# A change to a kernel

A Trainium2 kernel in raw Bass. Each change is traced through the code before it is run; then its result is given, and at the end why.

## The inputs

From the reference program:

~~~python
D_MODEL = 1024
BATCH = 1
SEQ = 512
DEPTH = 2
MLA_HEADS = 8
QK_NOPE_DIM = 64
QK_ROPE_DIM = 32
V_HEAD_DIM = 64
Q_LORA_RANK = 384
KV_LORA_RANK = 256
ROPE_THETA = 10000.0
Q_BLOCK = 128
MLA_WIDTH = MLA_HEADS * V_HEAD_DIM
POOL_WINDOWS = (2, 4, 8, 16)
POOL_GROUP_DIM = 64
POOL_WIDTH = len(POOL_WINDOWS) * POOL_GROUP_DIM
SG_HEADS = 4
SG_HEAD_DIM = 64
SG_WIDTH = SG_HEADS * SG_HEAD_DIM
SG_CHUNK = 128
D_MIX = MLA_WIDTH + POOL_WIDTH + SG_WIDTH
IN_COLS = Q_LORA_RANK + KV_LORA_RANK + QK_ROPE_DIM + POOL_WIDTH + 2 * SG_WIDTH
D_FF = -(-(8 * D_MODEL) // (3 * 256)) * 256
EPS = 1e-6
GRID_W = 64
CTX_LEN = 256
N_EVEN = (DEPTH + 1) // 2
N_ODD = DEPTH // 2
H_A = 4
DK_A = 128
DV_A = 128
H_B = 4
DK_B = 64
DV_B = 128
CONV_W = 3
CHUNK = 32
MIX_W = H_A * DV_A + H_B * DV_B
N_HEADS_C = 8
N_KV_C = 2
GROUP_C = N_HEADS_C // N_KV_C
HEAD_DIM = 128
AXIS_DIM = HEAD_DIM // 2
D_QKV_C = (N_HEADS_C + 2 * N_KV_C) * HEAD_DIM
D_FF_2 = ((8 * D_MODEL // 3 + 255) // 256) * 256
def setup_inputs(seed=0):
    out = dict(first_inputs(seed))
    for name, value in second_inputs(seed + 1).items():
        if name != "x":
            out[name + "_2"] = value
    return out
def setup_inputs(seed=0):
    import zlib
    import numpy as np
    out = dict(_drawn_inputs(seed))
    spreads = {}
    factors = {'q_norm': 8.0,
     'kv_norm': 6.834,
     'norm_g_2': 2.742,
     'hgrn_lb_2': 4.798,
     'ab_out_g_2': 8.0,
     'attn_qk_g_2': 8.0}
    for name, (base, spread) in spreads.items():
        noise = np.random.default_rng([zlib.crc32(name.encode()), seed]).standard_normal(out[name].shape)
        drawn = base * np.exp(spread * noise) if base else spread * noise
        out[name] = __import__('jax').numpy.asarray(drawn.astype(out[name].dtype))
    for name, factor in factors.items():
        out[name] = (out[name] * factor).astype(out[name].dtype)
    return out
~~~

## The kernel

This version passes the check below. Parts that the changes do not touch are left out, as marked.

~~~python
from contextlib import ExitStack, contextmanager
import numpy as np
import concourse.bass as bass
from concourse import mybir
F32 = mybir.dt.float32
F32R = mybir.dt.float32r
I32 = mybir.dt.int32
ALU = mybir.AluOpType
ACT = mybir.ActivationFunctionType
AX = mybir.AxisListType
P = 128
T = 512
# ... lines 13 to 24 left out
QUARTERS = (6, 6, 6, 4)
SLOT = 2048
# ... lines 27 to 31 left out
class Tally:
    def __init__(self, known):
        self.known, self.n, self.marks, self.bodies, self.loop = known, {}, {}, {}, {}
    def did(self, engine, *names):
        self.n[engine] = self.n.get(engine, 0) + 1
        self.also(engine, *names)
        return 1
    def also(self, engine, *names):
        where = self.loop.get(engine)
# ... lines 41 to 51 left out
    def now(self, engine):
        where = self.loop.get(engine)
        n = self.n.get(engine, 0)
# ... lines 55 to 59 left out
    def peeled(self, engine, name):
        start = self.n.get(engine, 0)
# ... lines 62 to 66 left out
    def turns(self, engine, handle, name, times, done=0):
        start = self.n.get(engine, 0)
# ... lines 69 to 72 left out
        body = self.n.get(engine, 0) - start
        self.bodies[engine, name] = (body, times)
        self.n[engine] = start + body * times
def tables():
# ... lines 77 to 114 left out
    place = np.zeros((P, 8, P))
    for j in range(8):
        place[32 * (j // 4) + j % 4, j, :] = 1.0
        place[64 + 32 * (j // 4) + j % 4, j, :] = 1.0
    cols["place"] = place.reshape(P, -1)
# ... lines 120 to 123 left out
            gates[8 * d + 4 + h, 64 + 32 * d + h] = 1.0
    cols["gates"] = gates
    at, parts = {}, []
    for name, a in cols.items():
        a = np.ascontiguousarray(a, np.float32)
        at[name] = (sum(x.shape[1] for x in parts), a.shape[1])
        parts.append(a)
    return np.concatenate(parts, axis=1), at
def build(nc, a, out, scratch, known):
    tally = Tally(known)
    did, at, now = tally.did, tally.at, tally.now
    ctx = ExitStack()
    with ctx:
        lowest = (nc.sbuf_base + 63) // 64 * 64
        top = nc.sbuf_base + nc.sbuf_bytes_remaining
        def size(shape):
            return 4 * int(np.prod(shape[1:]))
        def place(name, shape, dtype, offset):
            assert offset + size(shape) <= top, (name, offset, top)
            return nc.alloc_sbuf_tensor_at(name, list(shape), dtype, offset=offset)
        cursor = [lowest]
        def keep(name, shape, dtype=F32):
            t = place(name, shape, dtype, cursor[0])
            cursor[0] += (size(shape) + 31) // 32 * 32
            return t
        def lay(start, *wanted):
            made = []
            for name, shape, dtype in wanted:
                made.append(place(name, shape, dtype, start))
                start += (size(shape) + 63) // 64 * 64
            return (*made, start)
# ... lines 155 to 162 stand in the diff
        ncol, eps = keep("ncol", [P, 40]), keep("eps", [P, 1])
        ident, ones = keep("ident", [P, P]), keep("ones", [P, P])
        g_mix, g_ffn = keep("g_mix", [P, DEPTH, KD]), keep("g_ffn", [P, DEPTH, KD])
        g_q, g_kv = keep("g_q", [P, DEPTH, QL // P]), keep("g_kv", [P, DEPTH, KVL // P])
        g_pool, g_final = keep("g_pool", [P, DEPTH, 2]), keep("g_final", [P, KD])
        rope_cols = keep("rope_cols", [P, 4])
        mod, ada_b = keep("mod", [P, DEPTH, 6 * KD, 2]), keep("ada_b", [P, DEPTH, 6 * KD, 2])
        cvec = keep("cvec", [P, KD, 2])
        g_n = keep("g_n", [P, DEPTH, 4, KD])
        mcols = keep("mcols", [P, 4, 4, KD])
        lbe, lbs, lb, lb1 = keep("lbe", [P, 2, 3, HA]), keep("lbs", [P, 2, HA]), keep("lb", [P, 2, HA]), keep("lb1", [P, 2, HA])
        lbn = keep("lbn", [P, 2, HA])
        squared_x = keep("squared_x", [P, 2, 4])
        conv, g_ab, g_qk, gate_b = keep("conv", [P, 3, 4]), keep("g_ab", [P, KD]), keep("g_qk", [P, 2]), keep("gate_b", [16, 1])
        mlast = keep("mlast", [64, 1])
        dec = keep("dec", [P, 2, 4])
        mids, steps = keep("mids", [P, 2, T // CHUNK + 2]), keep("steps", [P, 4, TC // CHUNK])
        arena = (cursor[0] + 63) // 64 * 64
        trig, stage = lay(arena + size([P, 2, T]), ("trig", [P, T], F32))
        pool_edge, bsel, b_s, w_n, e = lay(arena, ("pool_edge", [P, 34], F32), ("bsel", [33, P], F32), ("b_s", [33, 2, P], F32), ("w_n", [P, 2, P], F32))
        assert e <= arena + size([P, 2, T])
        edges = pool_edge[:, 2:34].rearrange("p (k e t) -> p k e t", k=2, e=2)
        krope, end = lay(stage, ("krope", [P, T], F32))
        ug, vg, end = lay(end, ("ug", [P, 2, T], F32), ("vg", [P, 4, SGW], F32))
        latents = end
        cqH, cqL, ckH, ckL, end = lay(end, ("cqH", [P, 3, T], F32R), ("cqL", [P, 3, T], F32R),
                                      ("ckH", [P, 2, T], F32R), ("ckL", [P, 2, T], F32R))
        latq, latkv, vend = lay(end, ("latq", [P, 3, T], F32), ("latkv", [P, 2, T], F32))
        vtok, _ = lay(end, ("vtok", [P, 4, NH * VD], F32))
        pm, pt0, send = lay(vend, ("pm", [P, 4, T], F32), ("pt0", [P, 4, T], F32))
        pt1, _ = lay(latents, ("pt1", [P, 4, T], F32))
        pt = (pt0, pt1)
        prow, vstage = lay(vend, ("prow", [P, 2, T + 2 * PAD], F32))
        pw, pd, vr, _ = lay(vstage, ("pw", [P, 2, T + 2 * PAD], F32), ("pd", [P, 2, T], F32), ("vr", [P, 16], F32))
        vsq, _ = lay(vstage, ("vsq", [P, 4 * SGW], F32))
        qT, kend = lay(send, ("qT", [P, NH, T], F32))
# ... lines 199 to 205 stand in the diff
                                              ("carryA", [P, 2, HA, P], F32), ("carryB", [P, 2, 2, 2 * P], F32))
        run32, run128, see, hide, place_, gates, lasting2 = lay(
            lasting, ("run32", [P, T], F32), ("run128", [P, T], F32), ("see", [P, 2, P], F32), ("hide", [P, 2, P], F32),
            ("place", [P, 8, P], F32), ("gates", [P, P], F32))
        place_r, _ = lay(lasting2 - size([P, P]) - size([P, 8, P]), ("place_r", [P, 8, P], F32R))
        silu1, _ = lay(arena, ("silu1", [P, 2, T], F32))
        FH1, FL1, ctxend = lay(lasting2, ("FH1", [P, QUARTERS[0], T], F32R), ("FL1", [P, QUARTERS[0], T], F32R))
        cH, cL, ctxT1, _ = lay(lasting2, ("cH", [P, KD, TC], F32R), ("cL", [P, KD, TC], F32R), ("ctxT1", [P, KD, TC], F32))
        ctxin2, _ = lay(lasting2, ("ctxin2", [P, 2, D], F32))
        ctxin, _ = lay(stage + 76 * 1024, ("ctxin", [P, 2, D], F32))
        h_region = lowest + size([P, KD, T])
        adaw0, adaw1, acc, adaend = lay(lasting2 + 32 * 1024, ("adaw0", [P, KD // 2, 4 * P], F32), ("adaw1", [P, KD // 2, 4 * P], F32),
                                        ("acc", [P, 2, 2, 4 * P], F32))
        class Latent:
            def __init__(self):
                N = T
                self.n, self.N, self.sc = "t", N, N // P
                f = lambda name, *shape: (f"t_{name}", [P, *shape], F32)
                fr = lambda name, *shape: (f"t_{name}", [P, *shape], F32R)
                self.qa, self.ga, self.gb, s0, s1, self.va, self.vb, self.qb, self.kb, self.bg, last = lay(
                    lasting2, f("qa", HA, N), f("ga", HA, N), f("gb", HA, N), f("s0", HA, N), f("s1", HA, N), f("va", N // P, 4 * P),
                    f("vb", N // P, HA, P + 4), f("qb", 2, N), f("kb", 2, N), f("bg", N))
                self.s = (s0, s1)
                part = lasting2 + 3 * size([P, HA, N])
                whole = part + 2 * size([P, HA, N])
                self.braw, _ = lay(last, f("braw", HA, N + 2))
                self.ways, _ = lay(whole, f("both", 2, N // P, P))
                self.y, _ = lay(whole, f("y", KD, N))
                self.last, self.part = last, part
                self.five_at = last - size([P, 5, N])
                row = size([P, N])
                self.both = [lay(part + k * row, fr(x, N))[0] for k, x in ((0, "rb_both"), (1, "wi_both"))]
                inner = h_region + 14 * 1024
                self.states, logs = [], inner
                for z in range(2):
                    states, logs = lay(logs, f(f"states{z}", TC // CHUNK + 1, P))
                    self.states.append(states)
                self.logs, e = lay(logs, f("logs", 2, 2, N))
                self.first_logs, _ = lay(last, f("first_logs", 2, N))
                self.mids, self.steps = mids, steps
                assert e <= h_region + 2 * size([P, KD, T]), (e, h_region)
                self.colA, self.colW, self.colE, self.ktb, self.kw, cs0, cs1, self.dcol, e = lay(
                    inner, f("colA", N // P, 64), f("colW", N // P, 64), f("colE", N // P, 64), f("ktb", 2, N), f("kw", 2, 64),
# ... lines 249 to 256 stand in the diff
                return self.logs[:, h % 2, :, :] if h else self.first_logs
        class Pass:
            def __init__(self, n, N, start):
                self.n, self.N = n, N
                f = lambda name, *shape: (f"{n}_{name}", [P, *shape], F32)
                fr = lambda name, *shape: (f"{n}_{name}", [P, *shape], F32R)
                self.FH, self.FL, self.silu, e = lay(start, fr("FH", QUARTERS[0], N), fr("FL", QUARTERS[0], N), f("silu", 2, N))
                self.y2, _ = lay(adaend, f("y2", KD, N))
                assert e <= adaend
        class ContextPass:
            def __init__(self):
                N = TC
                self.n, self.N, self.sc, self.ch = "c", N, N // P, N // CHUNK
                f = lambda name, *shape: (f"c_{name}", [P, *shape], F32)
                fr = lambda name, *shape: (f"c_{name}", [P, *shape], F32R)
                self.qa, self.ga, self.gb, out, keys, self.qb, self.kb, values, e = lay(
                    ctxend, f("qa", HA, N), f("ga", HA, N), f("gb", HA, N), f("b0", HA, N), f("k0", HA, N), f("qb", 2, N), f("kb", 2, N),
                    f("va", N // P, 4 * P))
                self.va = values
                self.vb, self.bg, rows, = lay(e, f("vb", N // P, 4 * P), f("bg", N))
                self.b0, self.k0 = out, keys
                part = ctxend + 3 * size([P, HA, N])
                cs1, self.st1, _ = lay(part, f("cs1", N // P + 1, 2 * P), f("st1", N))
                self.ob, _ = lay(part + size([P, HA, N]), f("ob", HA, N))
                self.y, _ = lay(PT_.last, f("y", KD, N))
                assert e - size([P, N // P, 4 * P]) == ctxend + 24 * 1024
                self.rs, _ = lay(e - size([P, N // P, 4 * P]), f("rs", KD, N))
                self.b1, self.k1, states = lay(rows, f("b1", HA, N), f("k1", HA, N))
                self.states, self.e4, spare = lay(states, f("states", N // CHUNK, P), f("e4", N))
                self.braw, _ = lay(states, f("braw", HA, N + 2))
                *self.rows, r = lay(rows, *[f(x, N) for x in ("ig", "lf", "m", "bl", "ra", "rb", "wi", "wk", "em")])
                row = size([P, N])
                self.both = [lay(rows + k * row, fr(x, N))[0] for k, x in ((0, "rb_both"), (1, "wi_both"), (3, "em_both"))]
# ... lines 290 to 292 left out
                self.FH, self.FL, self.silu, e = lay(h_region, fr("FH", QUARTERS[0], N), fr("FL", QUARTERS[0], N), f("silu", 2, N))
                assert e <= h_region + 14 * 1024
                self.y2, _ = lay(PT_.last, f("y2", KD, N))
                self.nH, self.nL, _ = lay(lowest, fr("nH", KD, N), fr("nL", KD, N))
                self.kH, self.kL, e = lay(arena + size([P, 2, TC]) + size([P, 2, 2 * P]), fr("kH", KD, N), fr("kL", KD, N))
                assert e <= lasting2
        PT_ = Latent()
        PC = ContextPass()
        gained, _ = lay(ctxend + 24 * 1024, ("gained", [P, 4, T], F32))
        ctxT, _ = lay(PT_.part, ("ctxT", [P, KD, TC], F32))
        ra_wk, rb_em, _ = lay(arena, ("ra_wk", [P, T], F32), ("rb_em", [P, T], F32))
# ... lines 304 to 315 left out
        j_qH, _ = lay(j_end, ("j_qH", [P, NH, T], F32R))
        j_kH, c_kH, _ = lay(j_tail, ("j_kH", [P, 2, T], F32R), ("c_kH", [P, 2, TC], F32R))
        c_kL, _ = lay(arena, ("c_kL", [P, 2, TC], F32R))
        j_kL, _ = lay(lasting, ("j_kL", [P, 2, T], F32R))
        j_qL, _ = lay(lasting + size([P, 2, T]) + size([P, 4, 2 * P]), ("j_qL", [P, NH, T], F32R))
        five_rows = {"t": lay(PT_.five_at, ("t_five", [P, 5, T], F32))[0],
                     "m": lay(j_tail + size([P, 2, T]) + size([P, 2, TC]), ("m_five", [P, 5, T], F32))[0]}
        in_parts = lambda g: (j_qH[:, g, :], j_qL[:, g, :]) if g < NH else (j_kH[:, g - NH, :], j_kL[:, g - NH, :])
        PM = Pass("m", T, lasting)
        xin, _ = lay(latents, ("xin", [P, 4, D], F32))
        xtok, _ = lay(lasting + 28 * 1024, ("xtok", [P, 4, D], F32))
        gdiag, _ = lay(arena, ("gdiag", [P, KD, P], F32))
# ... lines 328 to 343 left out
        raw_loaded = [[sem(f"raw_loaded{b}_{part}") for part in range(2)] for b in range(2)]
# ... lines 345 to 353 left out
        def halves(name):
            return [(f"{name}.{part}{q}", n if part == "gu" else n // 3 * 2 if n == 6 else 2, SLOT if part == "gu" or n == 4 else 2 * n * P)
                    for q, n in enumerate(QUARTERS) for part in ("gu", "dn")]
        def columns_of(p):
            return [(f"{p}.ab", 12, SLOT), (f"{p}.ab12", 1, KD * P), (f"{p}.ab13", 4, SLOT)]
        first, size_of = {}, []
        names = []
        for l in range(DEPTH):
            names += [(f"b{l}.in", 6, SLOT), (f"b{l}.uq", 2, 1536), (f"b{l}.ukv", 1, SLOT), (f"b{l}.o", 4, SLOT)]
# ... lines 363 to 365 left out
        names += [("c.o", 4, SLOT), *columns_of("t"), *halves("c"), ("t.o", 4, SLOT)]
        latent = halves("t")
        names += [*latent[:-1], ("k.kv", 2, SLOT), latent[-1]]
        names += [("m.qkv", 6, SLOT), ("m.o", 4, SLOT)]
# ... lines 370 to 381 left out
        def come(c, part):
            return 16 * sum(n[part] for n in pieces_of[c % 2:c + 1:2])
        def parts(c):
            return (slice(0, cut_of[c]), slice(cut_of[c], size_of[c]))
        first_tile = [sum(QUARTERS[:q]) for q in range(len(QUARTERS) + 1)]
        first_unit = [sum(QUARTERS[:q]) + KD // 2 * q for q in range(len(QUARTERS))]
# ... lines 388 to 395 left out
        assert len(half_of) == 2 * len(modulations)
# ... lines 397 to 406 left out
        def shift(p, part):
            _, l, v = passes[p]
            return lambda k: mod[:, l, part * KD + k, v:v + 1]
# ... lines 410 to 418 left out
        def _(sp):
            def load(c, pieces):
                assert len(pieces) == sum(pieces_of[c])
                n = pieces_of[c][0]
                for part, some in enumerate((pieces[:n], pieces[n:])):
                    if c >= 2:
                        sp.wait_ge(weights_lo, 2 * (c - 2) + (1 if part == 0 and cut_of[c] <= cut_of[c - 2] else 2))
                    for dst, src in some:
                        sp.dma_start(dst, src).then_inc(raw_loaded[c % 2][part], 16)
            def columns(c, w, c0, cols=2 * P):
                view = slot(c, KD, cols)(raw)
                src = w[:, bass.ds(c0, cols)].rearrange("(k p) m -> p k m", p=P)
                return [(view[:, 2 * q:2 * q + 2, :], src[:, 2 * q:2 * q + 2, :]) for q in range(4)]
# ... lines 432 to 447 left out
            def feed_forward(n, w_g, g0, w_u, u0, w_d):
                for q, count in enumerate(QUARTERS):
                    for j in range(count):
                        t = first_tile[q] + j
                        c = first[f"{n}.gu{q}"] + j
                        view = raw[c % 2][:, :].rearrange("p (t k m) -> p t k m", t=2, k=KD)
                        pieces = []
                        for s, (w, at0) in enumerate(((w_g, g0), (w_u, u0))):
                            src = w[:, at0 + t * P:at0 + t * P + P].rearrange("(k p) m -> p k m", p=P)
                            pieces += [(view[:, s, 4 * i:4 * i + 4, :], src[:, 4 * i:4 * i + 4, :]) for i in range(2)]
# ... lines 458 to 461 left out
                    for c in range(first[f"{n}.dn{q}"], first[f"{n}.dn{q}"] + (4 if count == 6 else 2)):
                        cols = size_of[c] // count
                        o = (c - first[f"{n}.dn{q}"]) * cols
                        view = slot(c, count, cols)(raw)
                        src = w_d[first_tile[q] * P:first_tile[q + 1] * P, o:o + cols].rearrange("(k p) m -> p k m", p=P)
                        cuts = [count * i // 4 for i in range(5)]
                        load(c, [(view[:, cuts[i]:cuts[i + 1], :], src[:, cuts[i]:cuts[i + 1], :]) for i in range(4)])
# ... lines 469 to 501 left out
            def first_block_weights(l):
# ... lines 503 to 508 left out
                view = raw[(c + 2) % 2][:, :].rearrange("p (t k m) -> p t k m", t=2, k=KD)
                rows = w.rearrange("(k p) m -> p k m", p=P)
                r0 = QL + KVL
                load(c + 2, [(view[:, 0], rows[:, :, r0 - P:r0]), (view[:, 1, :, 0:96], rows[:, :, r0 - 64:r0 + 32]),
                             (view[:, 1, :, 96:112], rows[:, :, r0 + 16:r0 + 32]),
                             (view[:, 1, :, 112:128], rows[:, :, r0:r0 + 16])])
# ... lines 515 to 518 left out
                for n in range(2):
                    c = first[f"b{l}.uq"] + n
                    view = raw[c % 2][:, 0:1536].rearrange("p (k h m) -> p k h m", k=3, h=4)
                    src = a["w_uq"][l].rearrange("(k p) (h m) -> p k h m", p=P, h=NH)[:, :, 4 * n:4 * n + 4, :]
                    load(c, [(view[:, k, :, d:d + m], src[:, k, :, s0:s0 + m])
                             for k in range(3) for d, s0, m in ((0, 0, QK), (96, 80, 16), (112, 64, 16))])
                c = first[f"b{l}.ukv"]
                view = raw[c % 2][:, :].rearrange("p (t k h m) -> p t k h m", t=2, k=2, h=NH)
                src = a["w_ukv"][l].rearrange("(k p) (h t m) -> p t k h m", p=P, h=NH, t=2)
                load(c, [(view[:, t, k], src[:, t, k]) for t in range(2) for k in range(2)])
# ... lines 529 to 533 left out
            def column_weights(p):
# ... lines 535 to 538 left out
                view = slot(c + 12, KD, P)(raw)
                rows = w.rearrange("(k p) m -> p k m", p=P)
                load(c + 12, [(view[:, 4 * q:4 * q + 4, d:d + m], rows[:, 4 * q:4 * q + 4, s0:s0 + m])
# ... lines 542 to 570 left out
        def _(pool):
# ... lines 572 to 595 left out
            def low_parts(c0, c1):
                for c in range(c0, c1):
                    for part, cut in enumerate(parts(c)):
                        pool.wait_ge(weights_hi, 2 * c + part + 1)
                        nc.gpsimd.tensor_tensor(WL[c % 2][:, cut], raw[c % 2][:, cut], WH[c % 2][:, cut].bitcast(F32), ALU.subtract)\
# ... lines 601 to 616 left out
            for dst, name in ((run32[:, :], "run32f"), (run128[:, :], "run128f"), (see[:, 0, :], "see32f"), (see[:, 1, :], "see32b"),
                              (hide[:, 0, :], "hide128f"), (hide[:, 1, :], "hide128b"),
                              (place_[:, :, :].rearrange("p a b -> p (a b)"), "place"), (gates[:, :], "gates")):
# ... lines 620 to 646 left out
        def _(act):
# ... lines 648 to 650 left out
            def hi(c):
                if c >= CHUNKS:
                    return
                assert c == hi_made[0], (c, hi_made)
# ... lines 655 to 657 left out
                for part, cut in enumerate(parts(c)):
                    act.wait_ge(raw_loaded[c % 2][part], come(c, part))
                    nc.scalar.activation(WH[c % 2][:, cut], raw[c % 2][:, cut], ACT.Copy).then_inc(weights_hi, 1)
# ... lines 661 to 716 left out
            def feed_forward(n, silu=silu, N=T, between=iter(()), last=None):
                for q, count in enumerate(QUARTERS):
                    for j in range(count):
                        t = first_tile[q] + j
                        act.wait_ge(pe_done, at("pe", f"{n}.gate{t}"))
                        if t >= 2:
                            act.wait_ge(dve_done, at("dve", f"{n}.FL{t - 2}"))
                        nc.scalar.activation(silu[:, t % 2, :], G[2 * (t % 2)][:, 0:N], ACT.Silu).then_inc(act_done, did("act", f"{n}.silu{t}"))
                        hi(first[f"{n}.gu{q}"] + j + 2)
                        next(between, None)
                    for k in range(0, KD, 2):
                        if count == 6 or (k % 4 == 2 and not (last and k == 6)):
                            hi(first[f"{n}.dn{q}"] + (k // 2 if count == 6 else k // 4) + 2)
                        if count == 4 and last:
                            for j in EARLY[last[0]].get(k // 2, ()):
# ... lines 732 to 902 left out
            def context_recurrence():
# ... lines 904 to 937 left out
                act.wait_ge(dve_done, at("dve", "c.fr"))
# ... lines 939 to 1051 left out
            def latent_columns():
# ... lines 1053 to 1094 left out
                for d in range(2):
                    for j in range(HA):
# ... lines 1097 to 1100 left out
                        if d == 0 and j == 1:
                            act.wait_ge(dve_done, at("dve", "t.fr"))
# ... lines 1103 to 1118 left out
            def context_feed_forward(between):
                ps = PC
                for q, count in enumerate(QUARTERS):
                    for j in range(count):
                        t, bank = first_tile[q] + j, G[(first_unit[q] + j) % 2]
                        act.wait_ge(pe_done, at("pe", f"c.up{t}"))
                        if t >= 2:
                            act.wait_ge(dve_done, at("dve", f"c.FL{t - 2}"))
                        nc.scalar.activation(ps.silu[:, t % 2, :], bank[:, 0:TC], ACT.Silu).then_inc(act_done, did("act", f"c.silu{t}"))
# ... lines 1128 to 1306 left out
            def second_half(ps, x, between=iter(())):
# ... lines 1308 to 1310 left out
                feed_forward(n, ps.silu, N, between, (f"{n}.y2", lambda n, k: (ps.y2[:, k, :], lambda k: act.wait_ge(dve_done, at("dve", f"{n}.down3.{k}")))))
# ... lines 1312 to 1397 left out
        def _(dve):
# ... lines 1399 to 1480 left out
            def feed_forward(n, total, N=T, FH=FH, FL=FL, silu=silu, fresh=False, between=iter(()), last=None):
                for q, count in enumerate(QUARTERS):
                    for j in range(count):
                        t = first_tile[q] + j
                        dve.wait_ge(act_done, at("act", f"{n}.silu{t}"))
# ... lines 1486 to 1488 left out
                        V.tensor_tensor(FH[:, j, :], silu[:, t % 2, :], up, ALU.mult).then_inc(dve_done, did("dve", f"{n}.FH{t}"))
                        V.tensor_tensor(up, silu[:, t % 2, :], up, ALU.mult).then_inc(dve_done, did("dve", f"{n}.hf{t}"))
                        dve.wait_ge(dve_done, here())
                        V.tensor_tensor(FL[:, j, :], up, FH[:, j, :].bitcast(F32), ALU.subtract).then_inc(dve_done, did("dve", f"{n}.FL{t}"))
                        modulation(first[f"{n}.gu{q}"] + j)
                        next(between, None)
                    for k in range(KD):
                        if last and count == 4 and k == KD - 2:
                            for j in EARLY[last].get(KD // 2 - 1, ()):
# ... lines 1498 to 1510 left out
                        if k % 2:
                            if last and count == 4 and k < KD - 1:
                                for j in EARLY[last].get(k // 2, ()):
# ... lines 1514 to 1517 left out
            def first_mixing(l):
# ... lines 1519 to 1581 left out
                V.tensor_reduce(vr[:, :], vsq[:, :].rearrange("p (a m) -> p a m", m=64), AX.X, ALU.add).then_inc(dve_done, did("dve", f"{n}.vsum"))
# ... lines 1583 to 1619 left out
                def largest(s):
                    dve.wait_ge(pe_done, at("pe", f"{n}.sc{s}"))
                    dve.wait_ge(dve_done, here())
                    V.tensor_reduce(smx[:, s % 4, 0:1], SCORES[s % 4][:, :], AX.X, ALU.max).then_inc(dve_done, did("dve", f"{n}.mx{s}"))
# ... lines 1624 to 1704 left out
            def columns(p, parts):
                i, l, v = passes[p]
                dve.wait_ge(dve_done, here())
                for r in parts:
                    part = (1, 2, 4, 5)[r]
                    V.scalar_tensor_tensor(mcols[:, i, r, :], mod[:, l, part * KD:part * KD + KD, v], 1.0 if r % 2 == 0 else 0.0, g_n[:, l, r, :],
# ... lines 1711 to 1753 left out
            def context_recurrence():
# ... lines 1755 to 1764 left out
                own(V.tensor_copy(place_r[:, :, :].rearrange("p a b -> p (a b)"), place_[:, :, :].rearrange("p a b -> p (a b)")), "place")
# ... lines 1766 to 1841 left out
                own(V.tensor_copy(lf, S[0][64:128, 0:N]), "fr")
# ... lines 1843 to 1880 left out
                low, ss = rstd[:, 0:N], sq[:, 1, N:2 * N]
# ... lines 1882 to 1910 left out
                def out_b(z):
# ... lines 1912 to 1915 left out
                    own(V.tensor_scalar(low, M[0][:, N:2 * N], -1.0, None, ALU.mult), f"{m}.neg")
                    dve.wait_ge(dve_done, here())
                    own(V.tensor_tensor(low, low, S[1][:, N:2 * N], ALU.max), f"{m}.low")
                    dve.wait_ge(dve_done, here())
                    own(V.tensor_tensor(low, low, M[0][:, N:2 * N], ALU.max), f"{m}.low2")
                    dve.wait_ge(dve_done, here())
                    own(V.reciprocal(low, low), f"{m}.inv")
                    dve.wait_ge(dve_done, here())
                    if d == 0:
                        own(V.tensor_tensor(ps.ob[:, h, :], M[0][:, 0:N], low, ALU.mult), f"{m}.o")
                    else:
                        own(V.tensor_tensor(low, M[0][:, 0:N], low, ALU.mult), f"{m}.oo")
                        dve.wait_ge(dve_done, here())
                        own(V.tensor_tensor(ps.ob[:, h, :], ps.ob[:, h, :], low, ALU.add), f"{m}.o")
# ... lines 1930 to 2036 left out
            def fresh_normed(n, y, x):
                r, crossed, gained_sums, both = ncol[:, 0:4], S[1][:, 0:4], S[1][:, 4:8], ncol[:, 4:8]
                gy, gx, sh = gain(n, 1), gain(n, 2), shift(n, 3)
                def update(k):
                    V.scalar_tensor_tensor(ht[:, k % 2, :], y[:, k, :], gy(k), M[1][:, :], ALU.mult, ALU.mult).then_inc(dve_done, did("dve", f"{n}.d1.{k}"))
# ... lines 2042 to 2058 left out
                update(0)
                dve.wait_ge(act_done, at("act", f"{n}.n2.root"))
                V.reciprocal(ncol[:, 8:12], ncol[:, 12:16]).then_inc(dve_done, did("dve", f"{n}.n2.rec"))
                update(1)
                dve.wait_ge(pe_done, at("pe", f"{n}.n2.bc"))
                for k in range(KD):
# ... lines 2065 to 2068 left out
                    if k + 2 < KD:
                        update(k + 2)
# ... lines 2071 to 2073 left out
            def second_half(ps, x, p, y1, between=iter(())):
# ... lines 2075 to 2077 left out
                feed_forward(n, ps.y2, N, ps.FH, ps.FL, ps.silu, fresh=True, between=between, last=f"{n}.y2")
# ... lines 2079 to 2132 left out
            def gate_rows():
# ... lines 2134 to 2138 left out
                own(V.tensor_copy(lf, S[0][64:128, :]), "fr")
# ... lines 2140 to 2165 left out
            def context_feed_forward(between):
                ps, total = PC, PC.y2
                for q, count in enumerate(QUARTERS):
                    for j in range(count):
                        t, bank = first_tile[q] + j, G[(first_unit[q] + j) % 2]
                        dve.wait_ge(act_done, at("act", f"c.silu{t}"))
                        dve.wait_ge(dve_done, here())
                        up, gate = bank[:, TC:2 * TC], ps.silu[:, t % 2, :]
                        V.tensor_tensor(ps.FH[:, j, :], gate, up, ALU.mult).then_inc(dve_done, did("dve", f"c.FH{t}"))
                        V.tensor_tensor(up, gate, up, ALU.mult).then_inc(dve_done, did("dve", f"c.hf{t}"))
                        dve.wait_ge(dve_done, here())
                        V.tensor_tensor(ps.FL[:, j, :], up, ps.FH[:, j, :].bitcast(F32), ALU.subtract).then_inc(dve_done, did("dve", f"c.FL{t}"))
# ... lines 2178 to 2191 left out
            def latent_recurrence():
# ... lines 2193 to 2309 left out
                def sums_b(u):
# ... lines 2311 to 2314 left out
                    own(V.scalar_tensor_tensor(dcol, bank[:, :, P], -1.0, ps.colE[:, 2 * half:2 * half + 2, 32 * d + h], ALU.mult, ALU.max), f"B{u}.low")
# ... lines 2316 to 2451 left out
            def head_low(g):
                high, low = in_parts(g)
                dve.wait_ge(act_done, at("act", f"m.gH{g}"))
                dve.wait_ge(dve_done, here())
                V.tensor_tensor(low, turned(g), high.bitcast(F32), ALU.subtract).then_inc(dve_done, did("dve", f"m.gL{g}"))
# ... lines 2457 to 2476 left out
            for s in range(4 * NH + 4):
# ... lines 2478 to 2481 left out
                        dve.wait_ge(pe_done, at("pe", f"m.pv{q - 2}"))
                    V.tensor_copy(j_ptj[:, q % 2, T:T + TC], G[2 * (q % 2) + 1][:, 0:TC]).then_inc(dve_done, did("dve", f"m.pt{q}"))
                if s >= 4:
                    joint_low(s - 4)
                if s < 4 * NH:
                    dve.wait_ge(pe_done, at("pe", f"m.sc{s}"))
                    dve.wait_ge(dve_done, here())
                    col = jcol[:, s % 4, :]
                    V.tensor_reduce(col[:, 2:3], JOINT[s % 2][:, :], AX.X, ALU.max).then_inc(dve_done, did("dve", f"m.mx{s}"))
                    dve.wait_ge(dve_done, here())
                    V.tensor_scalar(col[:, 3:4], col[:, 2:3], -J_SCALE, None, ALU.mult).then_inc(dve_done, did("dve", f"m.nm{s}"))
                if 1 <= s <= 4 * NH:
                    q = s - 1
                    col = jcol[:, q % 4, :]
                    dve.wait_ge(act_done, at("act", f"m.exp{q}"))
                    V.reciprocal(col[:, 7:8], col[:, 4:5]).then_inc(dve_done, did("dve", f"m.rs_{q}"))
                    if 6 <= s < 10:
                        head_low(s - 2)
                    dve.wait_ge(dve_done, here())
                    V.tensor_scalar(j_pm[:, q % 4, :], j_pm[:, q % 4, :], col[:, 7:8], None, ALU.mult).then_inc(dve_done, did("dve", f"m.pn{q}"))
            def last_gains():
                for k in range(KD):
                    yield
                    V.tensor_scalar(gdiag[:, k, :], ident[:, :], gain("m", 3)(k), None, ALU.mult).then_inc(dve_done, did("dve", f"gdiag{k}"))
            second_half(PM, xT, "m", j_y, last_gains())
        @block.tensor
        def _(pe):
            mm = nc.tensor.matmul
            def three(dst, K, left, right):
                for k in range(K):
                    (lh, ll), (rh, rl) = left(k), right(k)
# ... lines 2513 to 2530 stand in the diff
                order = HEAD_ORDER if n == "t.m" else range(K)
                for k in order:
                    came(n, k)
                    for i, (dst, left, right, mark) in enumerate(groups):
                        (lh, ll), (rh, rl) = left(k), right(k)
                        for j, (x, y) in enumerate(((lh, rh), (lh, rl), (ll, rh))):
                            last = mm(dst, x, y, start=(k == order[0] and j == 0 and not (joint and i)), stop=(k == K - 1 and j == 2 and not (joint and i == 0)))
                        if k == K - 1:
                            last.then_inc(pe_done, did("pe", mark))
                    if n == "m.n2":
                        turned_residual(k)
            def came(n, k):
                if n == "b0.n1" and k == KD // 2:
                    pe.wait_ge(weights_lo, 2)
                if n == "t.m" and k == HEAD_ORDER[1]:
                    turned_head(HA - 1)
                pe.wait_ge(act_done, at("act", f"{n}.H{k}"))
                pe.wait_ge(dve_done, at("dve", f"{n}.L{k}"))
            def weights_of(c, view):
                return lambda k: (view(WH[c % 2], k), view(WL[c % 2], k))
            def features(H, L, cols=T):
                return lambda k: (H[:, k, 0:cols], L[:, k, 0:cols])
            def chunk(c):
                pe.wait_ge(weights_lo, 2 * c + 2)
            stats_before = [None]
            AWAKE = {"b0.n1", "b0.n2", "b1.n1", "t.y1", "t.n2", "t.y2", "m.n1", "m.y1", "m.n2", "m.y2"}
            def keep_busy(n, times):
                if n in AWAKE:
                    if n == "t.n1":
                        pe.wait_ge(act_done, at("act", "ctx.7"))
                    for _ in range(times):
# ... lines 2562 to 2626 left out
            summed = [0]
            def sums(p):
                if p < summed[0]:
                    return
                summed[0] = p + 1
                _, _, vs, _, part = piece(p)
                nv = len(vs)
                pe.wait_ge(dve_done, at("dve", f"ada.{2 * p + 1}"))
                if p >= 2:
                    pe.wait_ge(dve_done, at("dve", f"ada.mod{p - 2}"))
                for b in range(4):
                    for v in range(nv):
                        last = mm((M[1], S[1])[p % 2][:, nv * b + v:nv * b + v + 1], part[:, p % 2, v, b * P:b * P + P], ones[:, 0:1], start=True, stop=True)
                last.then_inc(pe_done, did("pe", f"ada.sum{p}"))
            def feed_forward(n, N=T, FH=FH, FL=FL, freed=(), between=iter(())):
                X = features(hH, hL, N)
                side = lambda s: (lambda w, k: w[:, :].rearrange("p (t k m) -> p t k m", t=2, k=KD)[:, s, k, :])
                freed = list(freed)
                def free_banks():
                    if len(freed) >= 2:
                        for engine, name in freed[-2]:
                            pe.wait_ge({"act": act_done, "dve": dve_done}[engine], at(engine, name))
                for q, count in enumerate(QUARTERS):
                    for j in range(count):
                        t = first_tile[q] + j
                        c = first[f"{n}.gu{q}"] + j
                        groups = [(G[2 * (t % 2) + s][:, 0:N], KD, side(s), X, f"{n}.{g}{t}") for s, g in enumerate(("gate", "up"))]
                        free_banks()
                        if t == 0:
                            chunk(c)
                            opening(f"{n}.n2", KD, [(dst, weights_of(c, view), X, mark) for dst, _, view, _, mark in groups])
# ... lines 2658 to 2664 stand in the diff
                        next(between, None)
                    cols = size_of[first[f"{n}.dn{q}"]] // count
                    for k in range(0, KD, 2):
                        c = first[f"{n}.dn{q}"] + k * P // cols
                        o = k * P % cols
                        free_banks()
                        b0 = (2 * (FT % 2) + k) % 4 if count == 4 else k % 4
                        lowered(c, [(G[b0 + s][:, 0:N], cols, o + s * P, f"{n}.dn{q}.{k + s}") for s in range(2)], count,
                                features(FH, FL, N), [f"{n}.FL{first_tile[q + 1] - i}" for i in (2, 1)] if k == 0 else None)
                        freed.append((("dve", f"{n}.down{q}.{k + 1}"),))
                        tally.also("pe", f"{n}.dn.last")
                        if (k + 2) * P % cols == 0:
                            tally.also("pe", f"used.{c}")
                        if count == 6:
                            sums_after(c)
                        if k == 4 and (n, q) in flush:
                            sums(flush[n, q])
                            sums(flush[n, q] + 1)
                        next(between, None)
                for _ in between:
                    pass
                for engine, name in (*freed[-2], *freed[-1]):
                    pe.wait_ge(dve_done, at(engine, name))
            def lowered(c, outs, count, X, lows, joint=False):
                part = lambda w, k, cols, o: w[c % 2][:, k * cols + o:k * cols + o + P]
                pe.wait_ge(weights_hi, 2 * c + 2)
                for ks in (range(count - 2), range(count - 2, count - 1), range(count - 1, count)):
                    if lows and ks[0] >= count - 2:
                        pe.wait_ge(dve_done, at("dve", lows[ks[0] - count]))
                    for i, (dst, cols, o, mark) in enumerate(outs):
                        for k in ks:
                            high, low = X(k)
                            mm(dst, part(WH, k, cols, o), high, start=(k == 0 and not (joint and i)), stop=False)
                            mm(dst, part(WH, k, cols, o), low, start=False, stop=False)
                pe.wait_ge(weights_lo, 2 * c + 2)
                for i, (dst, cols, o, mark) in enumerate(outs):
                    for k in range(count):
                        last = mm(dst, part(WL, k, cols, o), X(k)[0], start=False, stop=(k == count - 1 and not (joint and i == 0)))
# ... lines 2703 to 2706 left out
            def first_mixing(l):
# ... lines 2708 to 2713 left out
                X = features(hH, hL)
                def project(c, b, bank, name, view=None):
                    three(bank[:, :], KD, weights_of(c, view or blocks(2 * P)(b)), X).then_inc(pe_done, did("pe", f"{n}.{name}"))
# ... lines 2717 to 2720 left out
                opening(f"{n}.n1", KD, [(G[b][:, :], weights_of(c, blocks(2 * P)(b)), X, f"{n}.q{b}") for b in range(2)])
# ... lines 2722 to 2768 left out
                def queries(h0, h1):
                    for h in range(h0, h1):
# ... lines 2771 to 2778 left out
                        view = lambda w, k: w[:, 0:1536].rearrange("p (k h m) -> p k h m", k=3, h=4)[:, k, h % 4, :]
                        three(G[(h + 3) % 4][:, :], 3, weights_of(c, view), features(cqH, cqL)).then_inc(pe_done, did("pe", f"{n}.qh{h}"))
# ... lines 2781 to 2828 left out
            def out_first(n, b, ks):
                view = blocks(2 * P)(b)
                c = first[f"{n}.o"]
                for k in ks:
                    for j, (x, y) in enumerate(((WH, hH), (WH, hL), (WL, hH))):
                        last = mm(G[b][:, :], view(x[c % 2], k), y[:, k, :], start=(k == 0 and j == 0), stop=(k == NH // 2 - 1 and j == 2))
# ... lines 2835 to 2905 left out
            def columns(ps, H, L, opened, order, after):
                n, N, nsc = ps.n, ps.N, ps.sc
                c = first[f"{n}.ab"]
                X = features(H, L, N)
# ... lines 2910 to 2918 left out
                def tokens(j, name, first_group):
                    chunk(c + j)
                    for k in range(nsc):
# ... lines 2922 to 2925 left out
                        order.append(("dve", f"{n}.{name}{first_group + k}"))
                    used(j)
                def pair(j, name, reader, j0):
                    groups = []
                    for b in range(2):
                        free()
                        groups.append((G[len(order) % 4][:, 0:N], KD, blocks(2 * P)(b), X, f"{n}.{name}{j0 + b}"))
                        order.append((reader[0], f"{n}.{reader[1]}{j0 + b}"))
                    if j == 0:
                        chunk(c)
                        opening(opened, KD, [(dst, weights_of(c, view), X, mark) for dst, _, view, _, mark in groups])
                    else:
                        streamed(c + j, groups)
# ... lines 2939 to 2952 left out
                three(S[0][:, 0:N], KD, weights_of(c + 12, blocks(P)(0)), X).then_inc(pe_done, did("pe", f"{n}.bg"))
# ... lines 2954 to 3105 left out
            def context_feed_forward(between):
                X = features(PC.nH, PC.nL, TC)
                FX = features(PC.FH, PC.FL, TC)
# ... lines 3109 to 3116 left out
                for q, count in enumerate(QUARTERS):
                    for j in range(count):
# ... lines 3119 to 3121 left out
                        groups = [(bank[:, s * TC:s * TC + TC], KD, side(s), X, f"c.{g}{t}") for s, g in enumerate(("gate", "up"))]
                        free_bank()
                        if t == 0:
                            chunk(c)
                            opening("c.n2", KD, [(dst, weights_of(c, view), X, mark) for dst, _, view, _, mark in groups], joint=True)
                        else:
                            streamed(c, groups, joint=True)
                        tally.also("pe", f"used.{c}")
                        freed.append((("act", f"c.silu{t}"), ("dve", f"c.FL{t}")))
                        next(between, None)
                    cols = size_of[first[f"c.dn{q}"]] // count
                    for k in range(0, KD, 2):
# ... lines 3134 to 3137 left out
                        lowered(c, [(bank[:, s * TC:s * TC + TC], cols, o + s * P, f"c.dn{q}.{k + s}") for s in range(2)], count,
                                FX, [f"c.FL{first_tile[q + 1] - i}" for i in (2, 1)] if k == 0 else None, joint=True)
                        freed.append((("dve", f"c.down{q}.{k + 1}"),))
# ... lines 3141 to 3260 left out
            SCORE_READERS = ("t.fr", "t.h4", "t.h0", "t.h1", "t.h5", "t.h2", "t.h3", "t.h6")
# ... lines 3262 to 3289 left out
            def key_values():
# ... lines 3291 to 3303 left out
                X = features(PC.kH, PC.kL, TC)
                ready("k.n1", KD)
                chunk(c)
                for g in range(2):
                    three(S[0][:, g * TC:g * TC + TC], KD, weights_of(c, blocks(2 * P)(g)), X).then_inc(pe_done, did("pe", f"k.k{g}"))
# ... lines 3309 to 3330 left out
            def last_out(n, c):
                k, view = KD - 1, blocks(2 * P)(1)
                for q in range(KD):
                    for j, (x, y) in enumerate(((WH, hH), (WH, hL), (WL, hH))):
                        last = mm(out_bank(n, k)[:, :], view(x[c % 2], q), y[:, q, :], start=(q == 0 and j == 0), stop=(q == KD - 1 and j == 2))
# ... lines 3336 to 3382 left out
            def second_half(ps, between=iter(())):
                n, N = ps.n, ps.N
                fresh_columns(n)
                feed_forward(n, N, ps.FH, ps.FL, between=between)
# ... lines 3387 to 3489 left out
            def joint_out(b, ks):
                co = first["m.o"]
                view = blocks(2 * P)(b)
                for k in ks:
                    for j, (x, y) in enumerate(((WH, hH), (WH, hL), (WL, hH))):
                        last = mm(G[b][:, :], view(x[co % 2], k), y[:, k, :], start=(k == 0 and j == 0), stop=(k == KD - 1 and j == 2))
# ... lines 3496 to 3554 left out
def kernel(**inputs):
# ... lines 3556 to 3568 left out
    _, known = program(({}, {}))
    nc, again = program(known)
    assert again == known
    return run_bass_kernel_spmd(nc, [arrays], core_ids=[0]).results[0]["out"]
~~~

## The check

Each version is built for the chip and then run in the instruction-level simulator with its race detector on. The run must end, and the outputs must be finite and agree with the reference within bounds. A version can fail by a data race, a semaphore race, a deadlock, NaN or inf, wrong values, a read of memory that it has not written, or a refusal by the build. The simulator fills memory that was never written with NaN and refuses most reads of bytes that still belong to an earlier tile. The race detector takes semaphore waits and drains, with what follows from them, as order. Queue order serves between TensorE's matmuls and transposes, except in the row-tile case below; on another engine it does not order a compute instruction's write after an earlier compute instruction's read, whatever the distance. It also counts as data races, when nothing orders them, two engines on one PSUM bank and 32-partition quadrant, reads included; two matmuls from different row tiles of one tiling mode into one bank and quadrant; and two Pool instructions in which different Q7 cores both read or both write the same 16 partitions, the cores being counted from each operand's start partition. A wait on an engine's compute instruction covers its earlier compute instructions. Most reads of SBUF or PSUM bytes last written under another tensor's name are refused, padding included.

## Change 1, to the kernel above

~~~diff
--- before.py
+++ after.py
@@ -155,8 +155,13 @@
         xT = keep("xT", [P, KD, T])
         hH, hL = keep("hH", [P, KD, T], F32R), keep("hL", [P, KD, T], F32R)
         raw = [keep(f"raw{s}", [P, SLOT]) for s in range(2)]
-        WH = [keep(f"WH{s}", [P, SLOT], F32R) for s in range(2)]
-        WL = [keep(f"WL{s}", [P, SLOT], F32R) for s in range(2)]
+        WH, WL = [], []
+        for made, name, skips in ((WH, "WH", (0, 32)), (WL, "WL", (32, 32))):
+            for s, skip in enumerate(skips):
+                cursor[0] += skip
+                made.append(place(f"{name}{s}", [P, SLOT], F32R, cursor[0]))
+                cursor[0] += size([P, SLOT])
+        cursor[0] += 32
         sq = keep("sq", [P, 2, T])
         ht = keep("ht", [P, 2, T])
         rstd = keep("rstd", [P, T])
@@ -199,7 +204,9 @@
         kT, end1 = lay(kend, ("kT", [P, NH, T], F32))
         posi, posf, posn, _ = lay(send, ("posi", [P, T], I32), ("posf", [P, T], F32), ("posn", [P, T], F32))
         smx, _ = lay(end1, ("smx", [P, 4, 4], F32))
-        FH, FL, silu, _ = lay(stage, ("FH", [P, QUARTERS[0], T], F32R), ("FL", [P, QUARTERS[0], T], F32R), ("silu", [P, 2, T], F32))
+        FH, at_FL = lay(stage, ("FH", [P, QUARTERS[0], T], F32R))
+        FL, at_silu = lay(at_FL + 32, ("FL", [P, QUARTERS[0], T], F32R))
+        silu, _ = lay(at_silu + 32, ("silu", [P, 2, T], F32))
         w_s, w_sT, w_p, sgrow, _ = lay(stage + 76 * 1024, ("w_s", [P, 4, P], F32), ("w_sT", [P, 4, P], F32),
                                        ("w_p", [P, 2, P], F32), ("sgrow", [P, SGW], F32))
         kc, vc, carryA, carryB, lasting = lay(arena, ("kc", [P, 2, TC], F32), ("vc", [P, 2, 2 * P], F32),
@@ -249,8 +256,9 @@
                     f("cs0", 2, P + 4), f("cs1", 2, P + 4), f("dcol", 2, 2))
                 assert e <= h_region + 2 * size([P, KD, T]), (e, h_region)
                 self.cs = (cs0, cs1)
-                self.FH, self.FL, e = lay(lasting2, fr("FH", QUARTERS[0], N), fr("FL", QUARTERS[0], N))
-                assert e <= part
+                self.FH, e = lay(lasting2 + 32, fr("FH", QUARTERS[0], N))
+                self.FL, e = lay(e + 32, fr("FL", QUARTERS[0], N))
+                assert e <= part + 64
                 self.silu = ht
                 self.y2, _ = lay(adaend, f("y2", KD, N))
             def logs_of(self, h):
@@ -2513,18 +2521,23 @@
                     for j, (x, y) in enumerate(((lh, rh), (lh, rl), (ll, rh))):
                         last = mm(dst, x, y, start=(k == 0 and j == 0), stop=(k == K - 1 and j == 2))
                 return last
-            def streamed(c, groups, joint=False):
+            def streamed(c, groups, joint=False, walk=lambda rows: rows):
                 pe.wait_ge(weights_hi, 2 * c + 2)
                 for i, (dst, K, view, X, mark) in enumerate(groups):
                     for k in range(K):
                         high, low = X(k)
-                        mm(dst, view(WH[c % 2], k), high, start=(k == 0 and not (joint and i)), stop=False)
-                        mm(dst, view(WH[c % 2], k), low, start=False, stop=False)
+                        mm(walk(dst), view(WH[c % 2], k), walk(high), start=(k == 0 and not (joint and i)), stop=False)
+                        mm(walk(dst), view(WH[c % 2], k), walk(low), start=False, stop=False)
                 pe.wait_ge(weights_lo, 2 * c + 2)
                 for i, (dst, K, view, X, mark) in enumerate(groups):
                     for k in range(K):
-                        last = mm(dst, view(WL[c % 2], k), X(k)[0], start=False, stop=(k == K - 1 and not (joint and i == 0)))
+                        last = mm(walk(dst), view(WL[c % 2], k), walk(X(k)[0]), start=False, stop=(k == K - 1 and not (joint and i == 0)))
                     last.then_inc(pe_done, did("pe", mark))
+            def woven(parts, run):
+                return lambda rows: rows.rearrange("p (h i w) -> p i h w", h=parts, w=run)
+            WALKS = {4: woven(2, 16), 6: woven(2, 8), 8: woven(2, 4), 10: woven(2, 2), 12: woven(2, 32), 14: woven(2, 64),
+                     16: woven(4, 16), 18: woven(4, 4), 20: woven(8, 16)}
+            WALKS.update({5: woven(2, 128), 7: woven(4, 8), 9: woven(8, 4), 11: woven(4, 32)})
             def opening(n, K, groups, joint=False):
                 if n not in ("t.n2", "m.n2"):
                     keep_busy(n, 8)
@@ -2658,7 +2671,7 @@
                         else:
                             if n == "m" and t == 1:
                                 pe.wait_ge(act_done, at("act", f"m.xt{KD - 1}"))
-                            streamed(c, groups)
+                            streamed(c, groups, walk=WALKS.get(t, lambda rows: rows) if n == "m" else lambda rows: rows)
                         tally.also("pe", f"used.{c}")
                         freed.append((("act", f"{n}.silu{t}"), ("dve", f"{n}.FL{t}")))
                         sums_after(c)
~~~

### Trace

1. The diff, hunk by hunk.
 - Hunk 1: WH0, WH1, WL0, WL1 move by 0, 32, 64, 96 bytes, and everything kept later moves by 128.
 - Hunk 2: the default FL moves by 32 bytes and the default silu by 64.
 - Hunk 3: Latent FH moves by 32 and FL by 64. The bound becomes `assert e <= part + 64`.
 - Hunk 4: `streamed` gains `walk`, applied to the PSUM output and the moving operand. `woven` and `WALKS` are new.
 - Hunk 5: the walk is passed for n == "m" only. No semaphore, mark, chunk or flag changes.

2. Hunk 1 by hand. `size([P, SLOT])` is 8192. With cursor c the tensors start at c, c+8192+32, c+16384+64 and c+24576+96, and the last ends at c+32768+96. Then `cursor[0] += 32` gives c+32768+128. No two overlap. Offsets stay multiples of 32, which suits 4-byte elements. `keep` still starts on a 32-byte multiple, and since 128 is a multiple of 64, arena moves by exactly 128.

3. Do the shadowed names matter? `place` in the loop is the allocator with the signature (name, shape, dtype, offset), and the call matches it. The numpy `place` lives in `tables()`. WH and WL remain two-element lists, so `WH[c % 2]` is unchanged. `made.append` fills the right list in order 0, 1.

4. Space is tight, so it is added up.
 - xT 16384, hH and hL 32768, raw 16384, WH 16384, WL 16384, sq 4096, ht 4096, rstd 2048 make 108544.
 - ncol through rope_cols add 160+32+1024+128+64+64+32 = 1504, giving 110048.
 - mod and ada_b 1536, cvec 64, g_n 256, mcols 512, the four lb tensors 192, lbn and squared_x 64 give 112672.
 - conv 64, g_ab, g_qk, gate_b, mlast and dec 160, mids 160, steps 128 give 113184, rounded to 113216 if lowest is a multiple of 64.
 - Arena: lasting = arena+12288 and lasting2 = arena+23040. `PT_.last` = lasting2+40960+8192+8448+8192+2048 = lasting2+67840. braw takes 8224 more, so it ends at arena+99104.
 - The old end is 212320 and the new one 212448. The Trainium skill's SBUF page gives about 208 KiB usable, so a few hundred bytes remain. `top` itself and the joint tensors of the left-out lines are unseen, so this closes only for the printed tensors.

5. h_region is `lowest + size([P, KD, T])`, before the moved tensors, so the asserts on `inner`, states, logs and colA see the old numbers.

6. Default FH, FL, silu. FH is 6*512*4 = 12288 bytes. FH is [stage, +12288), FL [+12320, +24608), silu [+24640, +28736). The end is arena+6144+28736 = arena+34880. adaw0 starts at lasting2+32768 = arena+55808, and w_s and ctxin at stage+77824. The 64 bytes of growth reach neither. Readers and writers use the same objects and names.

7. Latent FH, FL. part = lasting2+3*8192 = lasting2+24576. FH is [lasting2+32, +12320), FL [+12352, +24640). The end is part+64, so the new assert holds with equality and the builder does not stop there. Also `part < adaw0`: adaw0 is at part+8192, untouched. adaend and y2 are farther.

8. What lies in [part, part+64)? Three printed views do: s0 (first 16 columns of head 0), `rb_both` (k = 0), and ctxT[:, 0, 0:16]. The new overlap is FL[:, 5, 496:512]. It is written only for j = 5, so in quarters 0, 1 and 2, with t = 5, 11, 17. The last quarter has j = 0..3 and ends FL at lasting2+12352+8192, below part.

9. Can s0 or rb_both be live then? They belong to the mixing of "t", whose output must pass t.o before the feed-forward. The write of FL5 follows `dve.wait_ge(act_done, at("act", f"{n}.silu{t}"))`, and silu5 follows `pe_done` of gate5. A wait on an engine's compute instruction covers its earlier compute instructions, so old accesses by Act, PE and DVE are behind it. A stale s0 value is not wanted afterwards.

10. Can ctxT be live? It fills exactly part to part+8192, between the old FL end and adaw0. If context columns were still read from it for "k.n1" after t = 5, FL5 would overwrite 16 of them. The kv work is `("k.kv", 2, SLOT)` just before the last two dn chunks, and its printed operands are PC.kH and PC.kL at arena+4096, which are other bytes ending at arena+20480. The lines that write ctxT and last read it are left out. This stays open as the main risk and cannot be turned into a found fault.

11. Later reads of FL5: `lowered` in dn0 reads `features(FH, FL, N)` with k = 5 after the `lows` wait on FL5. The bytes carry the FL name unless an unseen writer comes between.

12. Walks. `woven(2, 16)` on [P, 512] gives h = 2, i = 16, w = 16: strides h 256, i 16, w 1, iterated i, h, w. Every pair (parts, run) divides 512: products 32, 16, 8, 4, 64, 128, 64, 16, 128, 256, 32, 32, 128. The smallest i is 512/256 = 2, for t = 5. Each walk names all 512 columns once, three free dims after the partition, and dim 0 still steps the row. The whole output is one 2 KiB bank.

13. Does output element n receive the right product? `walk(dst)` and `walk(high)` use the same permutation of the same shape, so moving column p meets output column p. The stationary view is not walked. High, low and WL passes of one t share one walk. Had they differed, accumulation would still hold, because the location is what counts.

14. Flags: the start matmul at k = 0 clears bits over the bank and its quadrants and sets all 512 columns, and the others accumulate. Gate and up are in separate banks `G[2 * (t % 2) + s]`. The skill's PSUM page warns only that non-contiguous patterns slow matmuls. Runs of 2 (t = 10) keep pairs contiguous. No printed rule forbids a strided float32r operand, and the Trainium skill does not say more.

15. Selection: n == "m", N = T = 512, keys 4 to 20 below FT = 22. t = 0 takes `opening`, unlisted t takes identity. Joint and context calls use the default identity, so a 256-column tile is never woven. Readers Act `G[2 * (t % 2)][:, 0:N]` and DVE wait on the same marks, still on the last matmul.

16. Weighing. Waits, marks and counts are unchanged, and the permutation is exact. The riskiest new access is the FL5 write into the first 64 bytes at part. The silu5 wait closes it for s0 and rb_both, but for ctxT only unseen lines could. If that went wrong, an ordering race or wrong values would show first. Space comes second. The forecast is a pass, with clear doubt.

Verdict before the run: it passes the check (chance of passing: 62 in 100).

### Result

The version read memory that it had not written, or went out of bounds.

~~~text
RuntimeError: Attempt to read data for sbuf tensor ctxT_226 (id: 183) accessed memory that's potentially conflicting with
  - t_FL_177 (line 143, 
~~~

## Trying a fix

The message, cut after its first entry, says that a read of `ctxT` meets bytes that belong to `t_FL`. Step 10 left this open. `ctxT` starts at `PT_.part`, which is lasting2+24576. Two tensors of 12288 bytes filled lasting2 to `part` exactly, so the two new 32-byte skips push `FL[:, 5, 496:512]` into `ctxT[:, 0, 0:16]`. DVE writes those columns at t = 5, 11 and 17, and `ctxT` is read later, likely for "k.n1". `assert e <= part + 64` let the overlap through. The repair has to end FL at `part` while keeping the skips. Moving `ctxT` up would run it into `adaw0` at part+8192. Starting FH at lasting2-32 keeps the 32-byte gap and both offsets modulo 64. It takes only the last 8 columns of `gates`, likely dead by then.

~~~diff
--- before.py
+++ after.py
@@ -257,7 +257,7 @@
                 assert e <= h_region + 2 * size([P, KD, T]), (e, h_region)
                 self.cs = (cs0, cs1)
-                self.FH, e = lay(lasting2 + 32, fr("FH", QUARTERS[0], N))
+                self.FH, e = lay(lasting2 - 32, fr("FH", QUARTERS[0], N))
                 self.FL, e = lay(e + 32, fr("FL", QUARTERS[0], N))
-                assert e <= part + 64
+                assert e <= part
                 self.silu = ht
                 self.y2, _ = lay(adaend, f("y2", KD, N))
~~~

FH becomes [lasting2-32, lasting2+12256) and FL [lasting2+12288, part), so `ctxT` keeps all its bytes and the strict bound holds with equality. The new risk is `gates`, whose last 32 bytes FH0 overwrites; its use is likely confined to the gate rows before this feed-forward, and the silu0 wait follows the earlier matmuls. `kH` and `kL` end at arena+20480, below. The walks of "m", not yet known to have been reached, could hide a second fault. A pass is likely. Chance of passing: 80 in 100.

The patched version passed the check.

The run confirms the overlap as the fault, and the patch cures it: `t_FL` and `ctxT` no longer share bytes. It did not run on a chip. FL returns to its old offset, lasting2+12288, so the 32-byte gap survives only because FH moves down. That `gates` is dead by then was a guess at left-out lines; the run bears it out, but no assert guards FH's new lower edge.

## Why change 1 failed

The deciding rule is the check's: most reads of SBUF or PSUM bytes last written under another tensor's name are refused. Before the change the bound `assert e <= part` kept the latent FL off whatever was laid at `part`; the loosened bound let the build go on.

Which read it is lies in lines left out. The order of chunks fits the likely one, since `("k.kv", 2, SLOT)` stands just before t's last entry, the two chunks of t.dn3.

By the layout, a chip would be harmed too: the 16 context columns would hold low parts of t's products when read. That was not run.

The trace in hindsight. Step 10 had the right pair and arithmetic. It left the case open as the main risk, with k.kv's printed operands kH and kL as the only evidence against it, and the verdict was still a pass. By the mark `k.n1` those hold normalized features, likely made from `ctxT`; nothing checked that `ctxT` had been read for them before t = 5.

Printed signs pointed the other way. The old assert ended FL at part, where ctxT begins, and chunk order puts k.kv after nearly all of t. The read itself is not printed, so this made the fault probable rather than certain.

Step 7 is true as far as it goes: the new assert holds. That says nothing about safety, since the assert was the guard being relaxed.

Step 8's "Three printed views do" is short: ctxend = lasting2+24576 = part, so PC.qa starts there too, and `pm` (arena+47104 to arena+55296) and `xtok` (arena+40960 to arena+57344) cover those bytes, since part is arena+47616.

Step 16's "an ordering race or wrong values would show first" is wrong. The check refuses such a read by name. The patched version lacks the overlap but keeps the 128 added bytes of hunk 1, so the space that step 16 ranked second was no fault.

To carry over. When a change pads a tensor and relaxes the assert that bounded it, list every tensor that covers the added bytes, whether or not it starts at the old bound, and ask which stays live across the new writes. Treat each as live until a line shows that its last read comes before them or that it is written anew after them.
